# Retention–MoBA layer: transposing the first four heads' attention probabilities with VectorE 32×32 blocks and a DRAM round trip, and regrouping the later attention stages

A Trainium2 kernel in raw Bass, reviewed for correctness before it was run.

## The reference

~~~python
import math
import jax, jax.numpy as jnp
from jax import lax
import numpy as np
D_MODEL = 1024
BATCH = 1
SEQ = 256
DEPTH = 1
RET_HEADS = 4
RET_QK_DIM = 64
RET_V_DIM = 128
RET_CHUNK = 128
RET_WIDTH = RET_HEADS * RET_V_DIM
MOBA_HEADS = 8
MOBA_HEAD_DIM = 64
MOBA_WIDTH = MOBA_HEADS * MOBA_HEAD_DIM
MOBA_BLOCK = 256
MOBA_TOPK = 3
MOBA_QBLOCK = 64
REL_BUCKETS = 32
REL_MAX_DIST = 128
D_FF = -(-8 * D_MODEL // (3 * 256)) * 256
MIX_WIDTH = RET_WIDTH + MOBA_WIDTH
IN_COLS = 2 * RET_HEADS * RET_QK_DIM + 2 * RET_WIDTH + 3 * MOBA_WIDTH
EPS = 1e-6
ROPE_BASE = 10000.0
kernel_name = "hybrid_retention_moba_sandwich_block"
def rmsnorm(x, g):
    xf = x.astype(jnp.float32)
    y = xf * lax.rsqrt(jnp.mean(xf * xf, axis=-1, keepdims=True) + EPS)
    return (y * g.astype(jnp.float32)).astype(x.dtype)
def head_rmsnorm(x):
    xf = x.astype(jnp.float32)
    return (xf * lax.rsqrt(jnp.mean(xf * xf, axis=-1, keepdims=True) + EPS)).astype(x.dtype)
def rotary(x):
    s, d = x.shape[1], x.shape[-1]
    half = d // 2
    inv_freq = ROPE_BASE ** (-jnp.arange(half, dtype=jnp.float32) / half)
    ang = jnp.arange(s, dtype=jnp.float32)[:, None] * inv_freq[None, :]
    cos = jnp.cos(ang)[None, :, None, :]
    sin = jnp.sin(ang)[None, :, None, :]
    xf = x.astype(jnp.float32)
    x1, x2 = xf[..., :half], xf[..., half:]
    return jnp.concatenate([x1 * cos - x2 * sin, x2 * cos + x1 * sin], axis=-1).astype(x.dtype)
def t5_bucket(rel):
    n = jnp.maximum(rel, 0)
    max_exact = REL_BUCKETS // 2
    is_small = n < max_exact
    nf = jnp.maximum(n, 1).astype(jnp.float32)
    large = max_exact + (jnp.log(nf / max_exact) / math.log(REL_MAX_DIST / max_exact)
                         * (REL_BUCKETS - max_exact)).astype(jnp.int32)
    large = jnp.minimum(large, REL_BUCKETS - 1)
    return jnp.where(is_small, n, large)
def retention(q, k, v):
    b, s, h, dk = q.shape
    dv = v.shape[-1]
    c = RET_CHUNK
    n = s // c
    def to_chunks(t):
        return t.astype(jnp.float32).reshape(b, n, c, h, t.shape[-1]).transpose(1, 0, 3, 2, 4)
    qc, kc, vc = to_chunks(q), to_chunks(k), to_chunks(v)
    log_gamma = jnp.log1p(-jnp.exp(jnp.linspace(math.log(1.0 / 32), math.log(1.0 / 512), RET_HEADS)))
    log_gamma = log_gamma.astype(jnp.float32)
    idx = jnp.arange(c, dtype=jnp.float32)
    diff = idx[:, None] - idx[None, :]
    intra_decay = jnp.where(diff >= 0, jnp.exp(jnp.maximum(diff, 0.0)[None] * log_gamma[:, None, None]), 0.0)
    q_decay = jnp.exp((idx + 1.0)[None, :] * log_gamma[:, None])
    k_decay = jnp.exp((c - 1.0 - idx)[None, :] * log_gamma[:, None])
    chunk_decay = jnp.exp(c * log_gamma)
    def step(state, inp):
        qi, ki, vi = inp
        scores = jnp.einsum('bhid,bhjd->bhij', qi, ki) * intra_decay[None]
        o = jnp.einsum('bhij,bhje->bhie', scores, vi)
        o = o + jnp.einsum('bhid,bhde->bhie', qi * q_decay[None, :, :, None], state)
        new_state = state * chunk_decay[None, :, None, None] + jnp.einsum(
            'bhjd,bhje->bhde', ki * k_decay[None, :, :, None], vi)
        return new_state, o
    state0 = jnp.zeros((b, h, dk, dv), jnp.float32)
    _, o = lax.scan(step, state0, (qc, kc, vc))
    return o.transpose(1, 0, 3, 2, 4).reshape(b, s, h, dv).astype(v.dtype)
def moba_attention(q, k, v, rel_bias):
    b, s, h, d = q.shape
    bs = MOBA_BLOCK
    nb = -(-s // bs)
    sp = nb * bs
    pad = sp - s
    def prep(t):
        return jnp.pad(t, ((0, 0), (0, pad), (0, 0), (0, 0))).transpose(0, 2, 1, 3)
    q, k, v = prep(q), prep(k), prep(v)
    kb = k.reshape(b, h, nb, bs, d)
    vb = v.reshape(b, h, nb, bs, d)
    k_mean = jnp.mean(kb.astype(jnp.float32), axis=3)
    gate = jnp.einsum('bhsd,bhnd->bhsn', q.astype(jnp.float32), k_mean)
    q_blk = jnp.arange(sp) // bs
    fully_past = jnp.arange(nb)[None, :] < q_blk[:, None]
    gate = jnp.where(fully_past[None, None], gate, -jnp.inf)
    topk = min(MOBA_TOPK, nb)
    vals, sel = lax.top_k(gate, topk)
    valid = jnp.isfinite(vals)
    sel = jnp.where(valid, sel, 0)
    bias_t = rel_bias.T.astype(jnp.float32)
    scale = d ** -0.5
    bi = jnp.arange(b)[:, None, None, None]
    hi = jnp.arange(h)[None, :, None, None]
    kidx = jnp.arange(bs)
    def query_block(start):
        qs = lax.dynamic_slice_in_dim(q, start, MOBA_QBLOCK, axis=2)
        sel_b = lax.dynamic_slice_in_dim(sel, start, MOBA_QBLOCK, axis=2)
        valid_b = lax.dynamic_slice_in_dim(valid, start, MOBA_QBLOCK, axis=2)
        qp = start + jnp.arange(MOBA_QBLOCK)
        k_sel = kb[bi, hi, sel_b]
        v_sel = vb[bi, hi, sel_b]
        s_sel = jnp.einsum('bhqd,bhqnkd->bhqnk', qs, k_sel).astype(jnp.float32) * scale
        kp_sel = sel_b[..., None] * bs + kidx
        bias_sel = bias_t[hi[..., None], t5_bucket(qp[None, None, :, None, None] - kp_sel)]
        s_sel = jnp.where(valid_b[..., None], s_sel + bias_sel, -jnp.inf)
        own = start // bs
        k_own = lax.dynamic_index_in_dim(kb, own, axis=2, keepdims=False)
        v_own = lax.dynamic_index_in_dim(vb, own, axis=2, keepdims=False)
        s_own = jnp.einsum('bhqd,bhkd->bhqk', qs, k_own).astype(jnp.float32) * scale
        rel_own = qp[:, None] - (own * bs + kidx)[None, :]
        bias_own = bias_t[:, t5_bucket(rel_own)]
        s_own = jnp.where(rel_own[None, None] >= 0, s_own + bias_own[None], -jnp.inf)
        logits = jnp.concatenate([s_sel.reshape(b, h, MOBA_QBLOCK, topk * bs), s_own], axis=-1)
        p = jax.nn.softmax(logits, axis=-1).astype(v.dtype)
        p_sel = p[..., :topk * bs].reshape(b, h, MOBA_QBLOCK, topk, bs)
        p_own = p[..., topk * bs:]
        return (jnp.einsum('bhqnk,bhqnkd->bhqd', p_sel, v_sel)
                + jnp.einsum('bhqk,bhkd->bhqd', p_own, v_own))
    starts = jnp.arange(sp // MOBA_QBLOCK) * MOBA_QBLOCK
    o = lax.map(query_block, starts)
    o = o.transpose(1, 2, 0, 3, 4).reshape(b, h, sp, d)[:, :, :s]
    return o.transpose(0, 2, 1, 3)
def setup_inputs(seed: int = 0) -> dict:
    key = jax.random.key(seed)
    ks = jax.random.split(key, 12)
    f32 = jnp.float32
    def w(k, shape, fan_in):
        return jax.random.normal(k, shape, f32) * fan_in ** -0.5
    def gain(k):
        return 1.0 + 0.02 * jax.random.normal(k, (DEPTH, D_MODEL), f32)
    return {
        "x": jax.random.normal(ks[0], (BATCH, SEQ, D_MODEL), f32),
        "w_in": w(ks[1], (DEPTH, D_MODEL, IN_COLS), D_MODEL),
        "w_out": w(ks[2], (DEPTH, MIX_WIDTH, D_MODEL), MIX_WIDTH),
        "pre_mix_norm": gain(ks[3]),
        "post_mix_norm": gain(ks[4]),
        "pre_ffn_norm": gain(ks[5]),
        "post_ffn_norm": gain(ks[6]),
        "rel_bias": 0.5 * jax.random.normal(ks[7], (REL_BUCKETS, MOBA_HEADS), f32),
        "w_gate": w(ks[8], (DEPTH, D_MODEL, D_FF), D_MODEL),
        "w_up": w(ks[9], (DEPTH, D_MODEL, D_FF), D_MODEL),
        "w_down": w(ks[10], (DEPTH, D_FF, D_MODEL), D_FF),
    }
def reference(x, w_in, w_out, pre_mix_norm, post_mix_norm, pre_ffn_norm, post_ffn_norm,
              rel_bias, w_gate, w_up, w_down):
    b, s, _ = x.shape
    sizes = [RET_HEADS * RET_QK_DIM, RET_HEADS * RET_QK_DIM, RET_WIDTH, RET_WIDTH,
             MOBA_WIDTH, MOBA_WIDTH, MOBA_WIDTH]
    split_at = np.cumsum(sizes)[:-1].tolist()
    for layer in range(DEPTH):
        h = rmsnorm(x, pre_mix_norm[layer])
        proj = h @ w_in[layer]
        rq, rk, rv, rg, mq, mk, mv = jnp.split(proj, split_at, axis=-1)
        rq = rotary(rq.reshape(b, s, RET_HEADS, RET_QK_DIM))
        rk = rotary(rk.reshape(b, s, RET_HEADS, RET_QK_DIM)) * (RET_QK_DIM ** -0.5)
        rv = rv.reshape(b, s, RET_HEADS, RET_V_DIM)
        ret = head_rmsnorm(retention(rq, rk, rv)).reshape(b, s, RET_WIDTH)
        ret = jax.nn.silu(rg) * ret
        moba = moba_attention(mq.reshape(b, s, MOBA_HEADS, MOBA_HEAD_DIM),
                              mk.reshape(b, s, MOBA_HEADS, MOBA_HEAD_DIM),
                              mv.reshape(b, s, MOBA_HEADS, MOBA_HEAD_DIM),
                              rel_bias).reshape(b, s, MOBA_WIDTH)
        mix = jnp.concatenate([ret, moba], axis=-1) @ w_out[layer]
        x = x + rmsnorm(mix, post_mix_norm[layer])
        h = rmsnorm(x, pre_ffn_norm[layer])
        f = (jax.nn.silu(h @ w_gate[layer]) * (h @ w_up[layer])) @ w_down[layer]
        x = x + rmsnorm(f, post_ffn_norm[layer])
    return x
_drawn_inputs = setup_inputs
def setup_inputs(seed=0):
    import zlib
    import numpy as np
    out = dict(_drawn_inputs(seed))
    spreads = {}
    factors = {'post_mix_norm': 3.484, 'pre_ffn_norm': 3.235, 'post_ffn_norm': 4.753}
    for name, (base, spread) in spreads.items():
        noise = np.random.default_rng([zlib.crc32(name.encode()), seed]).standard_normal(out[name].shape)
        drawn = base * np.exp(spread * noise) if base else spread * noise
        out[name] = __import__('jax').numpy.asarray(drawn.astype(out[name].dtype))
    for name, factor in factors.items():
        out[name] = (out[name] * factor).astype(out[name].dtype)
    return out
~~~

## The kernel before

This version passed the check below.

Parts that the change does not touch are left out, as marked.

~~~python
import math
from contextlib import ExitStack
import numpy as np
import concourse.bass as bass
from concourse import mybir
F32 = mybir.dt.float32
F32R = mybir.dt.float32r
BF16 = mybir.dt.bfloat16
ALU = mybir.AluOpType
ACT = mybir.ActivationFunctionType
AX_X = mybir.AxisListType.X
P = 128
D = 1024
S = 256
NT = S // P
NK = D // P
RH, RD, RV = 4, 64, 128
MH, MD = 8, 64
MB = MH * MD // P
IN_COLS = 2 * RH * RD + 2 * RH * RV + 3 * MH * MD
DFF = -(-8 * D // (3 * 256)) * 256
EPS = 1e-6
BUCKETS, MAX_DIST = 32, 128
CW = 512
UNIT = 1024
RQK_COL, RV_COL, RG_COL, MQ_COL, MK_COL, MV_COL = range(6)
ORDER = [MQ_COL, MK_COL, MV_COL, RQK_COL, RV_COL, RG_COL]
NG = IN_COLS // CW
UPG = NK * CW // UNIT
KPU = UNIT // CW
N_IN = NG * UPG
WOUT_K = [4, 5, 6, 7, 0, 1, 2, 3]
N_OUT = len(WOUT_K)
FG = 256
NF = DFF // FG
GU = NK * 2 * FG // UNIT
DN = FG * D // (P * UNIT)
PER = GU + DN
RAW = 6
RING = 8
DRING = 4
HALVED = 4
WARM = 10
LEAD = 4
LO_UNITS = {15: [], 16: [], 17: [], 18: [19, 20], 19: [21, 22], 20: [23, 24]}
HI_UNITS = {19: [], 20: [23, 24]}
MASKED = 1e30
B, Q = 32, 4
REV = 2 * P + S // 2
QK_T, S0, RQK_T = 9, 10, 18
RS_U = 20
RPV_SLOT = {21: [0, 1], 22: [2, 3]}
FOURS = [10, 14]
FOURS_T = [13, 18]
FOURS_PV = [14, 20]
EVAC = [15, 21]
EVAC_LO = [17, 21]
XG_U = 22
def backwards(ap):
    *outer, (step, n) = [list(d) for d in ap.ap]
    return bass.AP(ap.tensor, ap.offset + (n - 1) * step, [*outer, [-step, n]])
def hybrid_layer(nc, xt, x, g_post_mix, g_pre_ffn, g_post_ffn, rel_bias,
                 w_in, w_out, w_gu, w_dn, ident_c, rope_c, decay_c, bucket_c, bias_row, h_rows, out):
    with ExitStack() as ctx:
        def sb(name, shape, dt=F32, scope=ctx):
            return scope.enter_context(nc.sbuf_tensor(name, shape, dt))
        def sem(name):
            return ctx.enter_context(nc.semaphore(name))
        raw = sb("raw", [P, RAW, UNIT])
        w_hi = sb("w_hi", [P, RING, UNIT], F32R)
        w_lo = sb("w_lo", [P, RING, UNIT], F32R)
        a_hi = sb("a_hi", [P, NK, S], F32R)
# ... lines 73 to 90 left out
        RET_ = 4
        FACTORS = [(what, t) for what in (X_, RET_, MIX_, X1_, F_) for t in range(NT)]
        with ExitStack() as attn:
            rv = sb("rv", [P, NT, CW], scope=attn)
            decay = sb("decay", [P, RH, 3 * P], scope=attn)
            rope = sb("rope", [P, NT, 3, RD // 2], scope=attn)
            lmin = sb("lmin", [P, NT, MH], scope=attn)
            esum = sb("esum", [P, NT, MH], scope=attn)
            erec = sb("erec", [P, NT, MH], scope=attn)
            rms4 = sb("rms4", [P, NT, RH], scope=attn)
            rs4 = sb("rs4", [P, NT, RH], scope=attn)
            with ExitStack() as early:
                qn = sb("qn", [P, NT, CW], scope=early)
                kn = sb("kn", [P, NT, CW], scope=early)
                xT = sb("xT", [P, NK + NK * S], scope=early)
                rel = sb("rel", [BUCKETS + 1, MH], scope=early)
                bucket = sb("bucket", [BUCKETS + 1, REV], scope=early)
                brow = sb("brow", [MH, REV], scope=early)
            with ExitStack() as late:
                rot = sb("rot", [P, NT, CW], scope=late)
                rqk = sb("rqk", [P, RH + RH // 2, S], scope=late)
                rs = sb("rs", [P, RH, 3 * P], scope=late)
                with ExitStack() as mid:
                    bias = sb("bias", [P, MH, S], scope=mid)
                    qT = sb("qT", [P, MB, S], scope=mid)
                    kT = sb("kT", [P, MB, S], scope=mid)
                    pr = sb("pr", [P, 4, 3 * P], scope=mid)
                    pT = sb("pT", [P, 4, 3 * P], scope=mid)
                with ExitStack() as tail:
                    ret = sb("ret", [P, NT, CW], scope=tail)
                    gate = sb("gate", [P, NT, CW], scope=tail)
                    mix = sb("mix", [P, NT, D], scope=tail)
        with ExitStack() as ffn:
            d_hi = sb("d_hi", [P, DRING, UNIT], F32R, scope=ffn)
            d_lo = sb("d_lo", [P, DRING, UNIT], F32R, scope=ffn)
            h_hi = sb("h_hi", [P, NT, DN, P], F32R, scope=ffn)
            h_lo = sb("h_lo", [P, NT, DN, P], F32R, scope=ffn)
            sil = sb("sil", [P, NT, FG], scope=ffn)
# ... lines 129 to 133 left out
        bank01 = ctx.enter_context(nc.psum_tensor("bank01", [P, 2, CW], F32))
        bank23 = ctx.enter_context(nc.psum_tensor("bank23", [P, 2, CW], F32))
        bank45 = ctx.enter_context(nc.psum_tensor("bank45", [P, 2, CW], F32))
        bank67 = ctx.enter_context(nc.psum_tensor("bank67", [P, 2, CW], F32))
        pj = [bank01, bank23]
        wk = bank45
        po = bank67
        ro = bank01
        pm = [bank67, bank23]
        ph = bank45
        def pg(g0):
            return bank45 if g0 % 2 else bank01
        pt = {0: bank01, NF - 1: bank45}
        pf = [bank67, bank23]
# ... lines 148 to 181 left out
        k_nat = sem("k_nat")
        v_nat = sem("v_nat")
        pn_ready = sem("pn_ready")
        ahead_hi = sem("ahead_hi")
        ahead_lo = sem("ahead_lo")
        rv_nat = sem("rv_nat")
        rot_ready = sem("rot_ready")
# ... lines 189 to 191 left out
        r_turned = sem("r_turned")
        qT_ready = sem("qT_ready")
        kT_ready = sem("kT_ready")
        qT_odd = sem("qT_odd")
        kT_odd = sem("kT_odd")
        rT_ready = sem("rT_ready")
        s_done = sem("s_done")
        l_ready = sem("l_ready")
        p_ready = sem("p_ready")
        pt_done = sem("pt_done")
        pT_ready = sem("pT_ready")
        pv_done = sem("pv_done")
        rs_done = sem("rs_done")
        rs_ready = sem("rs_ready")
        ro_done = sem("ro_done")
        sq4_done = sem("sq4_done")
        ret_ready = sem("ret_ready")
        mix_ready = sem("mix_ready")
        mix_turned = sem("mix_turned")
# ... lines 211 to 235 left out
        def gu_n(g, s):
            return N_IN + N_OUT + GU + PER * (g - 1) + s
        def dn_n(g, j):
            if isinstance(g, int) and g == NF - 1:
                return N_IN + N_OUT + GU + PER * g + j
            return N_IN + N_OUT + GU + PER * g + GU + j
        assert PER == RAW
        def score_bank(h):
            n, j = divmod(h, 4)
            return (pj[1 - n] if j < 2 else wk)[:, j % 2, :]
        H = P // 2
        def from_half(banks, half):
            return banks[:, half, :].rearrange("p (t b i) -> p t b i", b=MB, i=H)
        def by_half(dst, half):
            return dst[:, :, :].rearrange("p b (t f i) -> p t b f i", f=2, i=H)[:, :, :, half, :]
        def turned_halves(h):
            banks = wk if h % 4 < 2 else po
            return banks[:, :, h % 2 * 3 * H:(h % 2 + 1) * 3 * H].rearrange("p f (n i) -> p n f i", i=H)
        def retention_bank(h):
            return [wk[:, 0, :], wk[:, 1, :], po[:, 0, :], ro[:, 0, :]][h]
        def po_heads(j):
            return po[:, j, :].rearrange("p (n i) -> p n i", i=P)
        def turned_heads(m, j):
            return m[:, 4 + 2 * j:6 + 2 * j, :].rearrange("p b (t i) -> p (b t) i", i=P)
        def gain(k):
            return xT[:, k:k + 1]
        def x_block(k):
            return xT[:, NK + k * S:NK + (k + 1) * S]
        def wait_x_block(eng, k):
            if k == 0:
# ... lines 266 to 270 left out
        def wait_factor(eng, what, t):
            eng.wait_ge(rstd_ready, FACTORS.index((what, t)) + 1)
        def wait_projection(eng, group, t):
            if t == 0:
# ... lines 275 to 294 left out
        def _(sp):
            def load(n, slot, src):
                if not (isinstance(n, int) and n < RAW):
                    sp.wait_ge(lo_ready, n - RAW + 1)
                sp.dma_start(raw[:, slot, :], src).then_inc(raw_loaded[slot], 16)
            def load_x(k0, k1, done):
                a, b = (NK + k0 * S if k0 else 0), NK + k1 * S
                sp.dma_start(xT[:, a:b], xt[:, a:b]).then_inc(done, 16)
            for n in range(N_IN):
                if 5 <= n < 5 + NT:
                    sp.dma_start(xs[:, n - 5, :], x[(n - 5) * P:(n - 4) * P, :]).then_inc(x_loaded[n - 5], 16)
                if n == 6:
                    sp.dma_start(ident[:, :], ident_c).then_inc(ident_loaded, 16)
                if n < HALVED:
                    for i in range(KPU):
                        sp.dma_start(raw[:, n, i * CW:(i + 1) * CW], w_in[n][:, i * CW:(i + 1) * CW]
                                     ).then_inc(raw_half[n] if i == 0 else raw_loaded[n], 16)
                        if n == 0:
                            load_x(i, i + 1, xt_first if i == 0 else xt_loaded[0])
                        elif i == 0:
                            load_x(KPU * n, KPU * (n + 1), xt_loaded[n])
                elif n < NK // KPU:
                    load_x(KPU * n, KPU * (n + 1), xt_loaded[n])
                    load(n, n % RAW, w_in[n])
                else:
                    load(n, n % RAW, w_in[n])
                if n == 12:
                    sp.dma_start(rope[:, :, :, :], rope_c).then_inc(rope_loaded, 16)
                if n == 15:
                    sp.dma_start(decay[:, :, :], decay_c).then_inc(decay_loaded, 16)
                if n == 16:
                    sp.dma_start(gp[:, :], g_pre_ffn.broadcast_to([P, D])).then_inc(gp_loaded, 16)
                if n == 18:
                    sp.dma_start(gm[:, :], g_post_mix.broadcast_to([P, D])).then_inc(gm_loaded, 16)
            for i in range(N_OUT):
                load(N_IN + i, (N_IN + i) % RAW, w_out[i])
            base = N_IN + N_OUT
            for s in range(GU):
                load(base + s, (base + s) % RAW, w_gu[s])
            def store_squares(g):
                sp.wait_ge(sq_ready, NT * g)
                sp.dma_start(h_rows, hid_sq[:, :, :, :].rearrange("p q t c -> p q (t c)")).then_inc(sq_stored, 16)
            def load_turned(g):
                sp.wait_ge(sq_stored, 16 * g)
                row = NT * DN * B
                for q in range(Q):
                    sp.dma_start(hid_T[q * B:(q + 1) * B, :, :, :].rearrange("p q n i -> p q (n i)"),
                                 bass.AP(h_rows.tensor, q * row, [[Q * row, B], [B * Q * row, Q], [1, row]])
                                 ).then_inc(hT_loaded, 16)
            def group(g, n0):
                for s in range(GU):
                    load(gu_n(g, s), (n0 + s) % RAW, w_gu[GU * g + s])
                if not (isinstance(g, int) and g <= 2):
                    store_squares(g - 2)
                for j in range(DN):
                    load(dn_n(g - 1, j), (n0 + GU + j) % RAW, w_dn[DN * (g - 1) + j])
                if not (isinstance(g, int) and g <= 2):
                    load_turned(g - 2)
            group(1, gu_n(1, 0))
            group(2, gu_n(2, 0))
            sp.wait_ge(gu_done, 1)
            sp.dma_start(gf[:, :], g_post_ffn.broadcast_to([P, D])).then_inc(gf_loaded, 16)
            with sp.Fori(3, NF - 1, 2) as g:
                group(g, gu_n(3, 0))
                group(g + 1, gu_n(4, 0))
            store_squares(NF - 2)
            for j in range(DN):
                load(dn_n(NF - 1, j), dn_n(NF - 1, j) % RAW, w_dn[DN * (NF - 1) + j])
            load_turned(NF - 2)
            for t in range(NT):
                for c in range(2):
                    sp.wait_ge(res_ready, 2 * t + c + 1)
                    sp.dma_start(out[t * P:(t + 1) * P, c * CW:(c + 1) * CW],
                                 res[:, t, c * CW:(c + 1) * CW]).then_inc(out_stored, 16)
            sp.wait_ge(out_stored, 16 * 2 * NT)
        @block.gpsimd
        def _(pool):
# ... lines 372 to 381 left out
            pool.wait_ge(brow_ready, 1)
            pool.dma_start(bias_row, brow[:, :]).then_inc(brow_stored, 16)
            for i in range(NT):
                factor(i)
            pool.wait_ge(brow_stored, 16)
            pool.wait_ge(x_lo, NK)
            pool.dma_start(bias[:, :, :], bass.AP(bias_row.tensor, 0, [[1, P], [REV, MH], [1, S]])
                           ).then_inc(bias_loaded, 16)
            for what in (RET_, MIX_):
                for t in range(NT):
                    factor(FACTORS.index((what, t)))
            for c in range(2):
                cols = slice(c * CW, (c + 1) * CW)
# ... lines 395 to 397 left out
            for t in range(NT):
                factor(FACTORS.index((X1_, t)))
            for t in range(NT):
                factor(FACTORS.index((F_, t)))
        @block.scalar
        def _(act):
# ... lines 404 to 409 left out
            def squares(what, t, c, src):
# ... lines 411 to 413 left out
                act.activation(junk[:, 0:CW], src, ACT.Square, scale=1.0 / math.sqrt(D),
                               accum_out=ms[:, what, t, c:c + 1]).then_inc(sq_done, 1)
            act.dma_start(bucket[:, :], bucket_c).then_inc(rel_loaded, 16)
            act.dma_start(rel[0:BUCKETS, :], rel_bias).then_inc(rel_loaded, 16)
            act.wait_ge(half_ready, 1)
# ... lines 419 to 430 left out
                    act.activation(a_hi[:, k, :], x_block(k), ACT.Copy, scale=gain(k)).then_inc(x_hi, 1)
            def rows_out(dst, group, scale, done):
                for t in range(NT):
                    wait_projection(act, group, t)
                    act.activation(dst[:, t, :], pj[group % 2][:, t, :], ACT.Copy,
                                   scale=scale(t)).then_inc(done, 1)
            def r_x(t):
                return rstd[:, X_, t:t + 1]
            for u in range(N_IN):
                if u in EVAC:
                    j = EVAC.index(u)
                    act.wait_ge(pv_done, 4 * j + 4)
                    act.activation(turned_heads(m_hi, j), backwards(po_heads(j)), ACT.Copy
                                   ).then_inc(ahead_hi, 1)
                for h in range(u - 1 - S0, u + 3 - S0) if u - 1 in FOURS else ():
                    act.wait_ge(l_ready, h + 1)
                    for t, (a, b) in enumerate([(0, P), (P, 3 * P)]):
                        act.activation(pr[:, h % 4, a:b], pr[:, h % 4, a:b], ACT.Exp,
                                       bias=lmin[:, t, h:h + 1], scale=-1.0,
                                       accum_out=esum[:, t, h:h + 1]).then_inc(p_ready, 1)
                if u == QK_T + 1:
                    act.wait_ge(q_turned, 1)
                    act.activation(by_half(qT, 1), backwards(from_half(wk, 0)), ACT.Copy).then_inc(qT_ready, 1)
                    act.wait_ge(k_turned, 1)
                    act.activation(by_half(kT, 0), from_half(po, 0), ACT.Copy).then_inc(kT_ready, 1)
                if u == RQK_T + 1:
                    act.wait_ge(r_turned, 1)
                    for f in range(2):
                        act.activation(rqk[:, 0:RH, :].rearrange("p b (t f i) -> p t b f i", f=2, i=H)[:, :, :, f, :],
                                       bank23[:, f, :].rearrange("p (t b i) -> p t b i", b=RH, i=H), ACT.Copy
                                       ).then_inc(rT_ready, 1)
                if u - 1 in FOURS_T:
                    n = FOURS_T.index(u - 1)
                    for h in range(4 * n, 4 * n + 4):
                        act.wait_ge(pt_done, h // 2 * 2 + 2)
                        if n == 1:
                            act.wait_ge(pv_done, 4)
                        act.activation(pT[:, h % 4, :].rearrange("p (n f i) -> p n f i", f=2, i=H),
                                       turned_halves(h), ACT.Copy).then_inc(pT_ready, 1)
                if u == UPG:
                    act.wait_ge(nq_ready, 1)
                    wait_factor(act, X_, NT - 1)
                    rows_out(qn, 0, lambda t: nq[:, t:t + 1], q_nat)
                if u == 2 * UPG:
                    rows_out(kn, 1, r_x, k_nat)
                if u == 3 * UPG:
                    rows_out(v, 2, r_x, v_nat)
                if u == 5 * UPG:
                    rows_out(rv, 4, r_x, rv_nat)
                for n in HI_UNITS.get(u, [u + LEAD]):
                    hi_in(n)
                if u == 0:
                    act.wait_ge(brow_done, 1)
                    act.activation(brow[:, :], wk[0:MH, 0, 0:REV], ACT.Copy).then_inc(brow_ready, 1)
                if u < NT:
                    act.wait_ge(w_used, 1)
# ... lines 487 to 489 left out
                if u == XG_U + 1:
                    act.wait_ge(ro_done, RH)
                    for t in range(NT):
                        act.activation(ret[:, t, :], ro[:, t, :], ACT.Square, scale=1.0 / math.sqrt(RV)
                                       ).then_inc(sq4_done, 1)
            for t in range(NT):
                wait_projection(act, NG - 1, t)
                act.activation(gate[:, t, :], pj[1][:, t, :], ACT.Silu, scale=r_x(t)).then_inc(gate_ready, 1)
            for n in range(N_IN + LEAD, N_IN + N_OUT):
                hi_in(n)
            for t, b in ((0, 1), (1, 0)):
                act.wait_ge(mix_turned, t + 1)
                act.activation(m_hi[:, 0:4, t * P:(t + 1) * P],
                               wk[:, b, :].rearrange("p (b i) -> p b i", i=P), ACT.Copy
                               ).then_inc(mhi_ready, 1)
            for s in range(GU):
# ... lines 506 to 598 left out
        def _(dve):
# ... lines 600 to 624 left out
            def rotary(t):
# ... lines 626 to 630 left out
                def table(i, n):
                    return rope[:, t, i:i + 1, :].broadcast_to([P, n, half])
                wait_projection(dve, 3, t)
                dve.scalar_tensor_tensor(out=rot[:, t, :].rearrange("p (n d) -> p n d", d=half), in0=src,
# ... lines 635 to 640 left out
                dve.wait_ge(rot_ready, t + 1)
            def ahead_low(j):
                dve.wait_ge(ahead_hi, j + 1)
                dve.tensor_tensor(turned_heads(m_lo, j), backwards(po_heads(j)),
                                  turned_heads(m_hi, j).bitcast(F32), ALU.subtract
                                  ).then_inc(ahead_lo, 1)
            def logits(h):
                dve.wait_ge(s_done, h + 1)
                if h >= 4:
                    dve.wait_ge(pt_done, h - 3)
                for t, (a, b) in enumerate([(0, P), (P, 3 * P)]):
                    ins = dve.tensor_tensor_reduce(out=pr[:, h % 4, a:b], in0=score_bank(h)[:, a:b],
                                                   in1=bias[:, h, P - t * P:S], scale=1.0,
                                                   scalar=3.0e38, op0=ALU.add, op1=ALU.min,
                                                   accum_out=lmin[:, t, h:h + 1])
                ins.then_inc(l_ready, 1)
            for u in range(N_IN):
                if u == QK_T:
                    dve.wait_ge(q_turned, 1)
                    dve.tensor_copy(by_half(qT, 0), backwards(from_half(wk, 1))).then_inc(qT_odd, 1)
                    dve.wait_ge(k_turned, 1)
                    dve.tensor_copy(by_half(kT, 1), from_half(po, 1)).then_inc(kT_odd, 1)
                if u - 1 in FOURS:
                    if u == S0 + 1:
# ... lines 665 to 669 left out
                for h in scaled_heads:
                    dve.wait_ge(p_ready, NT * (h + 1))
                    small(dve.reciprocal(erec[:, :, h:h + 1], esum[:, :, h:h + 1]))
                    for t, (a, b) in enumerate([(0, P), (P, 3 * P)]):
                        dve.tensor_scalar(pr[:, h % 4, a:b], pr[:, h % 4, a:b], erec[:, t, h:h + 1], None,
                                          ALU.mult).then_inc(pn_ready, 1)
                if u == 4 * UPG:
                    dve.wait_ge(rope_loaded, 16)
                    rotary(0)
                if u == 4 * UPG + 1:
                    rotary(1)
                if u == EVAC_LO[0]:
                    ahead_low(0)
                if u <= RS_U:
                    for n in LO_UNITS.get(u, [u + LEAD]):
                        lo_in(n)
                if u < NT:
                    factor(X_, u, 2 * u + 2)
                if u == NT:
                    wait_factor(dve, X_, NT - 1)
                    dve.tensor_scalar(nq[:, :], rstd[:, X_, :], -1.0 / math.sqrt(MD), None, ALU.mult
                                      ).then_inc(nq_ready, 1)
                for h in range(RH) if u == RS_U + 1 else ():
                    if h == 0:
                        dve.wait_ge(decay_loaded, 16)
                    dve.wait_ge(rs_done, h + 1)
                    dve.tensor_tensor(rs[:, h, :], retention_bank(h)[:, 0:3 * P], decay[:, h, :],
                                      ALU.mult).then_inc(rs_ready, 1)
                if u > RS_U:
                    lo_in(u + LEAD)
                if u == EVAC_LO[1]:
                    ahead_low(1)
                if u == XG_U:
                    dve.wait_ge(gp_loaded, 16)
                    dve.wait_ge(pv_done, MH)
                    for t in range(NT):
                        dve.wait_ge(x_loaded[t], 16)
                        dve.tensor_tensor(xg[:, t, :], xs[:, t, :], gp[:, :], ALU.mult
                                          ).then_inc(xg_ready, 1)
                if u == XG_U + 1:
                    for t in range(NT):
# ... lines 711 to 716 left out
                    for t in range(NT):
                        wait_factor(dve, RET_, t)
                        dve.tensor_tensor(ret[:, t, :].rearrange("p (h e) -> p h e", e=RV),
                                          ro[:, t, :].rearrange("p (h e) -> p h e", e=RV),
                                          rs4[:, t, :].unsqueeze(2).broadcast_to([P, RH, RV]),
                                          ALU.mult).then_inc(ret_ready, 1)
            for t in range(NT):
                dve.wait_ge(gate_ready, t + 1)
                dve.wait_ge(ret_ready, t + 1)
                dve.tensor_tensor(mix[:, t, 0:CW], ret[:, t, :], gate[:, t, :], ALU.mult
                                  ).then_inc(mix_ready, 1)
            for n in range(N_IN + LEAD, N_IN + N_OUT):
                lo_in(n)
            dve.wait_ge(gm_loaded, 16)
            dve.wait_ge(xg_ready, NT)
            dve.tensor_tensor(gp[:, :], gm[:, :], gp[:, :], ALU.mult).then_inc(xg_ready, 1)
            for t, b in ((0, 1), (1, 0)):
                dve.wait_ge(mhi_ready, t + 1)
                dve.tensor_tensor(m_lo[:, 0:4, t * P:(t + 1) * P],
                                  wk[:, b, :].rearrange("p (b i) -> p b i", i=P),
                                  m_hi[:, 0:4, t * P:(t + 1) * P].bitcast(F32), ALU.subtract
                                  ).then_inc(mlo_ready, 1)
# ... lines 739 to 874 left out
        def _(pe):
# ... lines 876 to 890 left out
            def turn_all(banks, src, done):
                for t in range(NT):
                    for b in range(MB):
                        ins = turn_halves(banks[:, :, (t * MB + b) * H:(t * MB + b + 1) * H],
                                          src[:, t, b * P:(b + 1) * P])
                ins.then_inc(done, 1)
            ones = nc.const_aps.tensor(1.0, (P, CW), BF16)
            for _ in range(WARM):
                pe.matmul(bank67[:, 0, :], ones[:, 0:P], ones, start=True, stop=True)
            def bias_row_product():
                pe.wait_ge(rel_one, 1)
                pe.wait_ge(rel_loaded, 32)
                pe.matmul(wk[0:MH, 0, 0:REV], rel[:, :], bucket[:, :], start=True, stop=True
                          ).then_inc(brow_done, 1)
            def first_unit(u):
# ... lines 906 to 925 left out
            for u in range(N_IN):
# ... lines 927 to 931 left out
                for t in range(0 if u < HALVED else NT):
                    if s == 0:
                        if g == 2:
                            pe.wait_ge(q_nat, t + 1)
                        if g == 3:
                            pe.wait_ge(l_ready, 2)
                        if g == 4:
                            pe.wait_ge(l_ready, 6)
                        if g == 5:
                            pe.wait_ge(rT_ready, NT)
# ... lines 942 to 953 left out
                if u == QK_T:
                    pe.wait_ge(ident_loaded, 16)
                    pe.wait_ge(brow_ready, 1)
                    pe.wait_ge(q_nat, NT)
                    turn_all(wk, qn, q_turned)
                    pe.wait_ge(k_nat, NT)
                    turn_all(po, kn, k_turned)
                if u in FOURS:
                    n = FOURS.index(u)
                    pe.wait_ge(qT_ready, 1)
                    pe.wait_ge(qT_odd, 1)
                    pe.wait_ge(kT_ready, 1)
                    pe.wait_ge(kT_odd, 1)
                    if n == 1:
                        pe.wait_ge(pT_ready, 4)
                    for b in (2 * n, 2 * n + 1):
                        for t, keys in enumerate([slice(0, P), slice(0, S)]):
                            cols = slice(t * P, (2 * t + 1) * P)
                            for odd in range(2):
                                rows = slice(64 * odd, 64 * odd + 64)
                                ins = pe.matmul(score_bank(2 * b + odd)[:, cols], qT[rows, b, tile(t)],
                                                kT[rows, b, keys], start=True, stop=True)
                                if t == 1:
                                    ins.then_inc(s_done, 1)
                if u in FOURS_T:
                    n = FOURS_T.index(u)
                    pe.wait_ge(l_ready, 4 * n + 4)
                    for h in range(4 * n, 4 * n + 4):
                        if h == 6:
                            pe.wait_ge(ahead_lo, 1)
                        pe.wait_ge(pn_ready, NT * (h + 1))
                        for i in range(3):
                            ins = turn_halves(turned_halves(h)[:, i, :, :], pr[:, h % 4, i * P:(i + 1) * P])
                        ins.then_inc(pt_done, 1)
                if u == RQK_T:
                    for t in range(NT):
                        pe.wait_ge(rot_ready, t + 1)
                        for b in range(RH):
                            ins = turn_halves(bank23[:, :, (t * RH + b) * H:(t * RH + b + 1) * H],
                                              rot[:, t, b * P:(b + 1) * P])
                    ins.then_inc(r_turned, 1)
                if u == RS_U:
                    pe.wait_ge(rT_ready, NT)
                    pe.wait_ge(pT_ready, MH)
                    pe.wait_ge(ahead_lo, 1)
                    pe.wait_ge(rv_nat, NT)
                    for b in range(RH // 2):
                        for t, toks in enumerate([slice(0, S), slice(P, S)]):
                            for odd in range(2):
                                rows = slice(64 * odd, 64 * odd + 64)
                                ins = pe.matmul(retention_bank(2 * b + odd)[:, 2 * t * P:(2 + t) * P],
                                                rqk[rows, RH // 2 + b, tile(t)], rqk[rows, b, toks],
                                                start=True, stop=True)
                                if t == 1:
                                    ins.then_inc(rs_done, 1)
                if u in FOURS_PV:
                    n = FOURS_PV.index(u)
                    if n == 0:
                        pe.wait_ge(v_nat, NT)
                    pe.wait_ge(pT_ready, 4 * n + 4)
                    for b in (2 * n, 2 * n + 1):
                        for t in range(NT):
                            for odd in range(2):
                                rows = slice(64 * odd, 64 * odd + 64)
                                h = 2 * b + odd
                                ins = pe.matmul(po[rows, n, b % 2 * S + t * P:(b % 2 + 1) * S],
                                                v[:, t, h * MD:(h + 1) * MD], pT[:, h % 4, 2 * t * P:(t + 2) * P],
                                                start=(t == 0), stop=(t == 1))
                                if t == 1:
                                    ins.then_inc(pv_done, 1)
                for h in RPV_SLOT.get(u, []):
                    cols = slice(h * RV, (h + 1) * RV)
                    pe.wait_ge(rs_ready, RH)
                    pe.matmul(ro[:, 0, cols], rs[:, h, 0:P], rv[:, 0, cols], start=True, stop=True)
                    pe.matmul(ro[:, 1, cols], rs[:, h, P:2 * P], rv[:, 0, cols], start=True, stop=False)
                    pe.matmul(ro[:, 1, cols], rs[:, h, 2 * P:3 * P], rv[:, 1, cols],
                              start=False, stop=True).then_inc(ro_done, 1)
            def mixer(t, part, c, between=None):
                for i in range(4 * part, 4 * part + 4):
# ... lines 1033 to 1041 left out
                    if between and i == 4 * part + 1:
                        between()
                return ins
            for t, b in ((0, 1), (1, 0)):
                if t == 0:
                    pe.wait_ge(ahead_lo, 2)
                else:
                    pe.wait_ge(gate_ready, NT)
                for c in range(2):
                    mixer(t, 0, c)
                pe.wait_ge(mix_ready, t + 1)
                turn(wk[:, b, :], mix[:, t, 0:CW], 4, mix_turned)
            pe.wait_ge(mlo_ready, 1)
            for c in range(2):
# ... lines 1056 to 1131 left out
def _bucket(n):
    exact = BUCKETS // 2
    far = exact + (np.log(np.maximum(n, 1).astype(np.float32) / np.float32(exact))
                   / np.float32(math.log(MAX_DIST / exact)) * np.float32(BUCKETS - exact)).astype(np.int32)
    return np.where(n < exact, n, np.minimum(far, BUCKETS - 1))
def _constants():
    ident = np.eye(P, dtype=np.float32)
# ... lines 1139 to 1152 left out
    bucket[BUCKETS, ~past] = MASKED
    return {"ident_c": ident, "rope_c": rope, "decay_c": decay, "bucket_c": bucket}
def _laid_out(i):
    def a(name):
        return np.asarray(i[name])
    x = a("x")[0]
    w_in = a("w_in")[0].reshape(UPG, KPU, P, NG, CW)[:, :, :, ORDER]
    gate = a("w_gate")[0].reshape(GU, KPU, P, NF, FG)
    up = a("w_up")[0].reshape(GU, KPU, P, NF, FG)
    w_down = a("w_down")[0]
    in_squares = w_down[FG:FG * (NF - 1)].reshape(NF - 2, Q, DN, B, D).transpose(0, 2, 1, 3, 4)
    return {
        "xt": np.concatenate([a("pre_mix_norm")[0].reshape(NK, P).T,
                              x.T.reshape(NK, P, S).transpose(1, 0, 2).reshape(P, NK * S)], 1),
# ... lines 1167 to 1170 left out
        "rel_bias": a("rel_bias"),
        "w_in": w_in.transpose(3, 0, 2, 1, 4).reshape(N_IN, P, UNIT),
        "w_out": a("w_out")[0].reshape(NK, P, D)[WOUT_K],
        "w_gu": np.stack([gate, up], 4).transpose(3, 0, 2, 1, 4, 5).reshape(NF * GU, P, UNIT),
        "w_dn": np.concatenate([w_down[:FG].reshape(DN, P, D), in_squares.reshape(DN * (NF - 2), P, D),
                                w_down[FG * (NF - 1):].reshape(DN, P, D)]),
    }
def kernel(**inputs):
    import concourse.bacc as bacc
    from concourse.bass_utils import run_bass_kernel_spmd
    arrays = {k: np.ascontiguousarray(v) for k, v in {**_laid_out(inputs), **_constants()}.items()}
    nc = bacc.Bacc("TRN2", target_bir_lowering=False, num_devices=1)
    args = {k: nc.dram_tensor(f"in_{k}", v.shape, mybir.dt.from_np(v.dtype), kind="ExternalInput").ap()
            for k, v in arrays.items()}
    args["bias_row"] = nc.dram_tensor("bias_row", (MH, REV), F32, kind="Internal").ap()
    args["h_rows"] = nc.dram_tensor("h_rows", (P, Q, NT * DN * B), F32, kind="Internal").ap()
    args["out"] = nc.dram_tensor("out", (S, D), F32, kind="ExternalOutput").ap()
    hybrid_layer(nc, **args)
    r = run_bass_kernel_spmd(nc, [{f"in_{k}": v for k, v in arrays.items()}], core_ids=[0])
    return r.results[0]["out"].reshape(1, S, D)
~~~

## The change

The change takes the transposes of the first four MoBA heads' probabilities off TensorE. VectorE transposes 32×32 blocks into `pr_sq`, a view of the idle `pT`. One DMA stores them to `p_rows`, and four more bring them back into `pT_first` with keys on the partitions. Heads 4 to 7 keep the TensorE transpose, and all eight probability–value products now run together at `RS_U`. The evacuation of `po` moves to `EVAC_U`, and the retention scores move from `po` to the two banks of `ro`.

~~~diff
--- before.py
+++ after.py
@@ -50,18 +50,16 @@
 QK_T, S0, RQK_T = 9, 10, 18
 RS_U = 20
 RPV_SLOT = {21: [0, 1], 22: [2, 3]}
 FOURS = [10, 14]
-FOURS_T = [13, 18]
-FOURS_PV = [14, 20]
-EVAC = [15, 21]
-EVAC_LO = [17, 21]
+SQ_T, FOURS_T = 13, 18
+EVAC_U = 21
 XG_U = 22
 def backwards(ap):
     *outer, (step, n) = [list(d) for d in ap.ap]
     return bass.AP(ap.tensor, ap.offset + (n - 1) * step, [*outer, [-step, n]])
 def hybrid_layer(nc, xt, x, g_post_mix, g_pre_ffn, g_post_ffn, rel_bias,
-                 w_in, w_out, w_gu, w_dn, ident_c, rope_c, decay_c, bucket_c, bias_row, h_rows, out):
+                 w_in, w_out, w_gu, w_dn, ident_c, rope_c, decay_c, bucket_c, bias_row, h_rows, p_rows, out):
     with ExitStack() as ctx:
         def sb(name, shape, dt=F32, scope=ctx):
             return scope.enter_context(nc.sbuf_tensor(name, shape, dt))
         def sem(name):
@@ -115,8 +113,9 @@
                     qT = sb("qT", [P, MB, S], scope=mid)
                     kT = sb("kT", [P, MB, S], scope=mid)
                     pr = sb("pr", [P, 4, 3 * P], scope=mid)
                     pT = sb("pT", [P, 4, 3 * P], scope=mid)
+                    pT_first = sb("pT_first", [P, Q, 4, 3, B], scope=mid)
                 with ExitStack() as tail:
                     ret = sb("ret", [P, NT, CW], scope=tail)
                     gate = sb("gate", [P, NT, CW], scope=tail)
                     mix = sb("mix", [P, NT, D], scope=tail)
@@ -197,8 +196,11 @@
         rT_ready = sem("rT_ready")
         s_done = sem("s_done")
         l_ready = sem("l_ready")
         p_ready = sem("p_ready")
+        pr_sq_ready = sem("pr_sq_ready")
+        pr_sq_stored = sem("pr_sq_stored")
+        pT_loaded = sem("pT_loaded")
         pt_done = sem("pt_done")
         pT_ready = sem("pT_ready")
         pv_done = sem("pv_done")
         rs_done = sem("rs_done")
@@ -247,13 +249,18 @@
         def from_half(banks, half):
             return banks[:, half, :].rearrange("p (t b i) -> p t b i", b=MB, i=H)
         def by_half(dst, half):
             return dst[:, :, :].rearrange("p b (t f i) -> p t b f i", f=2, i=H)[:, :, :, half, :]
+        pr_sq = pT[:, :, :].rearrange("p h c -> p (h c)").rearrange("p (q h i c) -> p q h i c", q=Q, h=4, i=3)
+        def probabilities(h, t):
+            if h < 4:
+                return pT_first[:, :, h, 2 * t:2 + t, :].rearrange("p q i c -> p i q c")
+            return pT[:, h % 4, 2 * t * P:(t + 2) * P]
         def turned_halves(h):
             banks = wk if h % 4 < 2 else po
             return banks[:, :, h % 2 * 3 * H:(h % 2 + 1) * 3 * H].rearrange("p f (n i) -> p n f i", i=H)
         def retention_bank(h):
-            return [wk[:, 0, :], wk[:, 1, :], po[:, 0, :], ro[:, 0, :]][h]
+            return [wk[:, 0, :], wk[:, 1, :], ro[:, 0, :], ro[:, 1, :]][h]
         def po_heads(j):
             return po[:, j, :].rearrange("p (n i) -> p n i", i=P)
         def turned_heads(m, j):
             return m[:, 4 + 2 * j:6 + 2 * j, :].rearrange("p b (t i) -> p (b t) i", i=P)
@@ -317,8 +324,18 @@
                     load_x(KPU * n, KPU * (n + 1), xt_loaded[n])
                     load(n, n % RAW, w_in[n])
                 else:
                     load(n, n % RAW, w_in[n])
+                if n == SQ_T + LEAD + 4:
+                    sp.wait_ge(pr_sq_ready, 4)
+                    sp.dma_start(p_rows, pr_sq.rearrange("p q h i c -> p q (h i c)")).then_inc(pr_sq_stored, 16)
+                if n == SQ_T + LEAD + 6:
+                    sp.wait_ge(pr_sq_stored, 16)
+                    row = 4 * 3 * B
+                    for q in range(Q):
+                        sp.dma_start(pT_first[q * B:(q + 1) * B].rearrange("p q h i c -> p q (h i c)"),
+                                     bass.AP(p_rows.tensor, q * row, [[Q * row, B], [B * Q * row, Q], [1, row]])
+                                     ).then_inc(pT_loaded, 16)
                 if n == 12:
                     sp.dma_start(rope[:, :, :, :], rope_c).then_inc(rope_loaded, 16)
                 if n == 15:
                     sp.dma_start(decay[:, :, :], decay_c).then_inc(decay_loaded, 16)
@@ -436,10 +453,9 @@
                                    scale=scale(t)).then_inc(done, 1)
             def r_x(t):
                 return rstd[:, X_, t:t + 1]
             for u in range(N_IN):
-                if u in EVAC:
-                    j = EVAC.index(u)
+                for j in range(2) if u == EVAC_U else ():
                     act.wait_ge(pv_done, 4 * j + 4)
                     act.activation(turned_heads(m_hi, j), backwards(po_heads(j)), ACT.Copy
                                    ).then_inc(ahead_hi, 1)
                 for h in range(u - 1 - S0, u + 3 - S0) if u - 1 in FOURS else ():
@@ -458,14 +474,12 @@
                     for f in range(2):
                         act.activation(rqk[:, 0:RH, :].rearrange("p b (t f i) -> p t b f i", f=2, i=H)[:, :, :, f, :],
                                        bank23[:, f, :].rearrange("p (t b i) -> p t b i", b=RH, i=H), ACT.Copy
                                        ).then_inc(rT_ready, 1)
-                if u - 1 in FOURS_T:
-                    n = FOURS_T.index(u - 1)
-                    for h in range(4 * n, 4 * n + 4):
-                        act.wait_ge(pt_done, h // 2 * 2 + 2)
-                        if n == 1:
-                            act.wait_ge(pv_done, 4)
+                if u - 1 == FOURS_T:
+                    act.wait_ge(pr_sq_stored, 16)
+                    for h in range(4, MH):
+                        act.wait_ge(pt_done, h // 2 * 2 - 2)
                         act.activation(pT[:, h % 4, :].rearrange("p (n f i) -> p n f i", f=2, i=H),
                                        turned_halves(h), ACT.Copy).then_inc(pT_ready, 1)
                 if u == UPG:
                     act.wait_ge(nq_ready, 1)
@@ -646,9 +660,9 @@
                                   ).then_inc(ahead_lo, 1)
             def logits(h):
                 dve.wait_ge(s_done, h + 1)
                 if h >= 4:
-                    dve.wait_ge(pt_done, h - 3)
+                    dve.wait_ge(pr_sq_ready, h - 3)
                 for t, (a, b) in enumerate([(0, P), (P, 3 * P)]):
                     ins = dve.tensor_tensor_reduce(out=pr[:, h % 4, a:b], in0=score_bank(h)[:, a:b],
                                                    in1=bias[:, h, P - t * P:S], scale=1.0,
                                                    scalar=3.0e38, op0=ALU.add, op1=ALU.min,
@@ -677,10 +691,12 @@
                     dve.wait_ge(rope_loaded, 16)
                     rotary(0)
                 if u == 4 * UPG + 1:
                     rotary(1)
-                if u == EVAC_LO[0]:
-                    ahead_low(0)
+                for h in range(4) if u == SQ_T else ():
+                    dve.wait_ge(pn_ready, NT * (h + 1))
+                    dve.transpose(pr_sq[:, :, h, :, :].rearrange("p q i c -> p i q c"),
+                                  pr[:, h, :].rearrange("p (i q c) -> p i q c", i=3, q=Q)).then_inc(pr_sq_ready, 1)
                 if u <= RS_U:
                     for n in LO_UNITS.get(u, [u + LEAD]):
                         lo_in(n)
                 if u < NT:
@@ -696,10 +712,10 @@
                     dve.tensor_tensor(rs[:, h, :], retention_bank(h)[:, 0:3 * P], decay[:, h, :],
                                       ALU.mult).then_inc(rs_ready, 1)
                 if u > RS_U:
                     lo_in(u + LEAD)
-                if u == EVAC_LO[1]:
-                    ahead_low(1)
+                for j in range(2) if u == EVAC_U else ():
+                    ahead_low(j)
                 if u == XG_U:
                     dve.wait_ge(gp_loaded, 16)
                     dve.wait_ge(pv_done, MH)
                     for t in range(NT):
@@ -964,9 +980,10 @@
                     pe.wait_ge(qT_odd, 1)
                     pe.wait_ge(kT_ready, 1)
                     pe.wait_ge(kT_odd, 1)
                     if n == 1:
-                        pe.wait_ge(pT_ready, 4)
+                        pe.wait_ge(l_ready, 4)
+                        pe.wait_ge(v_nat, NT)
                     for b in (2 * n, 2 * n + 1):
                         for t, keys in enumerate([slice(0, P), slice(0, S)]):
                             cols = slice(t * P, (2 * t + 1) * P)
                             for odd in range(2):
@@ -974,14 +991,11 @@
                                 ins = pe.matmul(score_bank(2 * b + odd)[:, cols], qT[rows, b, tile(t)],
                                                 kT[rows, b, keys], start=True, stop=True)
                                 if t == 1:
                                     ins.then_inc(s_done, 1)
-                if u in FOURS_T:
-                    n = FOURS_T.index(u)
-                    pe.wait_ge(l_ready, 4 * n + 4)
-                    for h in range(4 * n, 4 * n + 4):
-                        if h == 6:
-                            pe.wait_ge(ahead_lo, 1)
+                if u == FOURS_T:
+                    pe.wait_ge(l_ready, MH)
+                    for h in range(4, MH):
                         pe.wait_ge(pn_ready, NT * (h + 1))
                         for i in range(3):
                             ins = turn_halves(turned_halves(h)[:, i, :, :], pr[:, h % 4, i * P:(i + 1) * P])
                         ins.then_inc(pt_done, 1)
@@ -993,10 +1007,9 @@
                                               rot[:, t, b * P:(b + 1) * P])
                     ins.then_inc(r_turned, 1)
                 if u == RS_U:
                     pe.wait_ge(rT_ready, NT)
-                    pe.wait_ge(pT_ready, MH)
-                    pe.wait_ge(ahead_lo, 1)
+                    pe.wait_ge(pT_ready, 4)
                     pe.wait_ge(rv_nat, NT)
                     for b in range(RH // 2):
                         for t, toks in enumerate([slice(0, S), slice(P, S)]):
                             for odd in range(2):
@@ -1005,20 +1018,18 @@
                                                 rqk[rows, RH // 2 + b, tile(t)], rqk[rows, b, toks],
                                                 start=True, stop=True)
                                 if t == 1:
                                     ins.then_inc(rs_done, 1)
-                if u in FOURS_PV:
-                    n = FOURS_PV.index(u)
-                    if n == 0:
-                        pe.wait_ge(v_nat, NT)
-                    pe.wait_ge(pT_ready, 4 * n + 4)
-                    for b in (2 * n, 2 * n + 1):
+                if u == RS_U:
+                    pe.wait_ge(v_nat, NT)
+                    pe.wait_ge(pT_loaded, 16 * Q)
+                    for b in range(MB):
                         for t in range(NT):
                             for odd in range(2):
                                 rows = slice(64 * odd, 64 * odd + 64)
                                 h = 2 * b + odd
-                                ins = pe.matmul(po[rows, n, b % 2 * S + t * P:(b % 2 + 1) * S],
-                                                v[:, t, h * MD:(h + 1) * MD], pT[:, h % 4, 2 * t * P:(t + 2) * P],
+                                ins = pe.matmul(po[rows, b // 2, b % 2 * S + t * P:(b % 2 + 1) * S],
+                                                v[:, t, h * MD:(h + 1) * MD], probabilities(h, t),
                                                 start=(t == 0), stop=(t == 1))
                                 if t == 1:
                                     ins.then_inc(pv_done, 1)
                 for h in RPV_SLOT.get(u, []):
@@ -1183,8 +1194,9 @@
     args = {k: nc.dram_tensor(f"in_{k}", v.shape, mybir.dt.from_np(v.dtype), kind="ExternalInput").ap()
             for k, v in arrays.items()}
     args["bias_row"] = nc.dram_tensor("bias_row", (MH, REV), F32, kind="Internal").ap()
     args["h_rows"] = nc.dram_tensor("h_rows", (P, Q, NT * DN * B), F32, kind="Internal").ap()
+    args["p_rows"] = nc.dram_tensor("p_rows", (P, Q, 4 * 3 * B), F32, kind="Internal").ap()
     args["out"] = nc.dram_tensor("out", (S, D), F32, kind="ExternalOutput").ap()
     hybrid_layer(nc, **args)
     r = run_bass_kernel_spmd(nc, [{f"in_{k}": v for k, v in arrays.items()}], core_ids=[0])
     return r.results[0]["out"].reshape(1, S, D)
~~~

## The check

The check is the build for the chip, then a run in the instruction-level simulator with its race detector on. The run must end, and the outputs must be finite and agree with the reference within bounds. The ways it can end:

A. it passes
B. a data race: two accesses to the same memory (SBUF, PSUM or DRAM) that nothing orders, a PSUM bank conflict among them
C. a semaphore race: a wait that different increments can meet, or an increment or clear that is not ordered with a wait and can change what the wait sees
D. deadlock or hang: instructions wait on each other for ever, whether the build finds the cycle, the simulator stops, or the run times out
E. NaN or inf turns up in an output or on the way
F. wrong values: finite, but they differ from the reference by more than the check allows
G. a read of memory that was never written or still holds another tile's data, or an access out of bounds
H. the build refuses the kernel: no space, an operand or instruction that the hardware rules do not allow, or a check of the builder such as low-precision accumulation
I. the chip stops the program with an error

## The review, before the run

**Layout of the new path.** The VectorE transpose gives `pr_sq[32R+c, q, h, i, c'] = pr[32R+c', h, 128i+32q+c]`.
- The load AP `[[Q * row, B], [B * Q * row, Q], [1, row]]` at offset `q * row`, with row 384, puts this at `pT_first[32q+c, R, h, i, c']`. The partition is the key, and (R, c') is the query row.
- `probabilities` reorders to (i, q, c). It takes blocks 0:2 for t=0 (256 columns) and 2:3 for t=1 (128 columns), matching the `po` slices.
- The reversed query order is unchanged, so `backwards(po_heads(j))` still fits. All of `pT_first` is written.

**`pr`.** The transposes wait `pn_ready, NT * (h + 1)`. `logits(h>=4)` waits `pr_sq_ready, h - 3` before overwriting the slot. Safe.

**`pT` as `pr_sq`.** VectorE writes it and SP stores after `pr_sq_ready, 4`. ScalarE overwrites it only after `pr_sq_stored, 16`. TensorE no longer reads it early. Safe.

**DRAM and `pT_first`.** The loads wait `pr_sq_stored, 16`. Four loads add 64, and TensorE waits `16 * Q` = 64. `pT_first` sits past the `early` overlay (about 19 KiB against 38 KiB and more), so no earlier tenant owns it.

**PSUM.**
- Heads 4 and 5 score into bank01 after `v_nat, NT`, and heads 6 and 7 into `wk` after `l_ready, 4`. Both replace the old `pT_ready` wait.
- Transposes of heads 4 to 7 write `wk` after `l_ready, MH`. They write `po`, free since `kT_ready`/`kT_odd`.
- `pt_done` now totals 4, and ScalarE waits 2, 2, 4, 4. It reads `wk` while TensorE writes `po`, so the banks differ.
- Retention scores use `wk` and `ro` after `pT_ready, 4` and `rv_nat, NT`. The two row tiles go to different banks. The next writes to `ro` wait `rs_ready, RH`.
- Products fill bank 6, then bank 7. `pv_done` 4 and 8 match `4 * j + 4`. `start=True` for b=1 clears the bits of a group already finished.
- VectorE reads bank j after `ahead_hi, j + 1`, while ScalarE may read the other bank. The mixer waits `ahead_lo, 2` before reusing bank67.

**Deadlock.**
- SP blocks after load 21 until VectorE reaches u=13, which needs raw units only through 16.
- Loads 22 and 23 need `lo_ready` 17 and 18, reached at u=12 and u=13. The reload is at n=23, inside `range(N_IN)`.
- TensorE at u=20 needs that reload, which does not depend on u=20.
- ScalarE at u=21 waits `pv_done` before `hi_in(25)`, and VectorE's `lo_in(25)` follows. There is no cycle.
- The transposes must come after `scaled_heads` for heads 0 to 3. Its condition is not shown. The old TensorE step at u=13 waited on the same counts, and this loop precedes the transposes in the body, so u=12 or 13 works.

**Operands.** The moving operand has three free dimensions (2, 4, 32), within a three-dimensional pattern. The transpose has three (3, 4, 32) on each side. Both assume the builder accepts them against a flat output or input.

**Numerics.** The transpose moves fp32 bits and the sums are unchanged.

**Least trust: SBUF space.** `pT_first` adds 6 KiB to `mid`, making the attention scope 11 + 16 + 34 = 61 KiB. The always-live tensors come to roughly 146 to 149 KiB: `raw` 24, weight rings 64, `a`/`m` pairs 32, rows and gains about 24, and scratch. The Trainium skill's SBUF page gives about 208 KiB usable, so this is close, and part of the list is not shown. Placing `pr_sq` inside `pT` rather than in a new buffer suggests the budget was counted.

Chances: A 70%, B 5%, C 1%, D 5%, E 1%, F 4%, G 2%, H 11%, I 1%.

Forecast: A

## The result

The version failed with a data race.

~~~text
PsumBankConflict: PSUM bank conflict (core 0): PE WRITE(bank23) and the earlier DVE READ(bank23) both use PSUM bank 3, partitions 0-31, and nothing orders them: the earlier instruction is DVE instruction #103 and engine PE is only synchronized with DVE instructions through #100. Two engines may not access one 2048-byte PSUM bank within the same 32-partition quadrant at the same time, reads included and whether or not their bytes overlap (here partitions 0-127 on DVE and 0-127 on PE): the bank is one single-ported RAM per partition and the hardware does not arbitrate. On trn2 the NEFF runs to completion and NRT reports TRAINIUM_NC_ERROR_TYPE_PSUM_COLLISION (NRT_EXEC_COMPLETED_WITH_ERR, code 1004), a colliding read can return corrupted data and a colliding Activation or DVE write is mostly dropped; measured for every pairing of a PE write, an Activation read or write and a DVE read or write in one block, clean across quadrants and across banks. Order the two with a semaphore wait, or put them on different banks. (neuron-cc's scheduler fences such pairs, in a pass concourse does not run; Tile serializes the accesses to each PSUM bank.)
Prior Instruction I-997 : DVE TensorScalarPtr out=[dt.float32@junk_set+32:[[512, 128], [64, 8], [1, 32]]] in=[dt.float32@bank23_set+512:[[1024, 128], [64, 8], [1, 32]], dt.float32@rstd_set+1:[[8, 128], [1, 1]], dt.float32@rope_set+128:[[192, 128], [0, 8], [1, 32]]] op0=AluOpType.mult reverse0=False op1=AluOpType.mult reverse1=False apply_transpose=False is_tensor_scalar_addr=False is_scalar_tensor_tensor=True is_tensor_tensor_scan=False negate_second_output=False  update:S[stat]++1
Current Instruction I-1695 :  PE Matmult out=[dt.float32@bank23_set+512:[[1024, 128], [1, 64]]] in=[dt.float32@ident_set+8256:[[128, 64], [1, 64]], dt.float32@rot_set+65536:[[1024, 64], [1, 128]]] start_tensor_calc=True stop_tensor_calc=True is_transpose=True tile_size=(64, 128) tile_position=(64, 0) 
~~~

## The repair

A later version passed the same check. Against the failing version:

~~~diff
--- before.py
+++ after.py
@@ -994,20 +994,20 @@
                                     ins.then_inc(s_done, 1)
                 if u == FOURS_T:
                     pe.wait_ge(l_ready, MH)
                     for h in range(4, MH):
                         pe.wait_ge(pn_ready, NT * (h + 1))
                         for i in range(3):
                             ins = turn_halves(turned_halves(h)[:, i, :, :], pr[:, h % 4, i * P:(i + 1) * P])
                         ins.then_inc(pt_done, 1)
                 if u == RQK_T:
+                    pe.wait_ge(rot_ready, NT)
                     for t in range(NT):
-                        pe.wait_ge(rot_ready, t + 1)
                         for b in range(RH):
                             ins = turn_halves(bank23[:, :, (t * RH + b) * H:(t * RH + b + 1) * H],
                                               rot[:, t, b * P:(b + 1) * P])
                     ins.then_inc(r_turned, 1)
                 if u == RS_U:
                     pe.wait_ge(rT_ready, NT)
                     pe.wait_ge(pT_ready, 4)
                     pe.wait_ge(rv_nat, NT)
                     for b in range(RH // 2):
~~~

## Why

**The fault.** `pj = [bank01, bank23]`, and the projection of group 3 (`RQK_COL`) sits in `bank23`: tokens 0–127 in half 0 (bank 2), tokens 128–255 in half 1 (bank 3). VectorE consumes it with `rotary(0)` at `u == 4 * UPG` and `rotary(1)` at `u == 4 * UPG + 1`. `UPG` is 8·512/1024 = 4, so these are trips 16 and 17.

TensorE writes the turned result back into the same two banks at `u == RQK_T`, trip 18. For each `t` it does `pe.wait_ge(rot_ready, t + 1)` and then `turn_halves(bank23[:, :, ...], ...)`. That slice takes both halves. The index `t` chooses columns within a bank, not the bank. So the blocks of t=0 already write bank 3, while their wait covers only `rotary(0)`.

**The message fits this.**
- The earlier VectorE instruction reads `bank23_set+512`, which is half 1, with `rstd_set+1` and `rope_set+128`. One `t` of `rope` is 96 elements, so 128 is t=1, table 1. This is part of `rotary(1)`.
- The TensorE write goes to `bank23_set+512` from `rot_set+65536`. A partition row of `rot` is 1024 elements, so this is partition 64, column 0: t=0, b=0, the second half of the first pair.
- TensorE knows VectorE only "through #100", and the read is #103.

**Why the earlier kernel passed.** Before trip 18's `RQK_T` step, TensorE met `if h == 6: pe.wait_ge(ahead_lo, 1)` in the `FOURS_T` step of the same trip. VectorE raised that count in `ahead_low(0)` at `EVAC_LO[0] = 17`, which stands after `rotary(1)` in the loop body. The wait protected `po` by intent of its place, but it also put TensorE behind every read of `rotary(1)`. The change moved `ahead_low` to trip 21 and deleted the wait.

Nothing else covers the gap. Unit 18's low part is made at trip 14 (`u + LEAD`), and `LO_UNITS` is empty for 15, 16 and 17, so a wait for that unit's low part does not reach `rotary(1)`. The `l_ready` and `pn_ready` waits did not reach #103 either, by the tool's own count.

**The repair.** It hoists one wait, `pe.wait_ge(rot_ready, NT)`, above the loop and drops the per-`t` wait. A count of 2 comes from `rotary(1)`, so TensorE writes neither bank until both halves have been read. This cures the order; it does not hide the check. It adds no cycle: the failing version already waited for that count in the same step, before its t=1 transposes, and the t=0 transposes raise no count of their own that `rotary(1)` could wait for (`r_turned` is raised after both). Every changed line of the repair belongs to the cure. The deleted `ahead_lo` waits were not put back, and the repaired version passed without them.

**Not settled.** The message does not say which instruction #100 is. The end of `rotary(0)` fits. The cost of the later start of the t=0 transposes is not measured.

## On a chip

Yes, if the two overlap or swap on the chip: the Trainium skill's PSUM page says a TensorE write and a VectorE read of one bank and quadrant raise `PSUM_COLLISION` (status 1004) and the reader mostly gets wrong data. By the code the bytes overlap too: the t=0 blocks fill columns 0–255 of bank 3, which `rotary(1)` reads, so an early TensorE would destroy part of the query/key projection. How often the timing would allow it is not run.

## The review in hindsight

The forecast A was wrong; a data race had 5%. The gap is in the PSUM list: "Transposes of heads 4 to 7 write `wk` after `l_ready, MH`. They write `po`, free since `kT_ready`/`kT_odd`." What these sentences say of `wk` and `po` was not contradicted. But for the removed `pe.wait_ge(ahead_lo, 1)` they ask whether `po` is still safe, and not what else TensorE learned about VectorE from it.

The list covers bank01, `wk`, `po`, `ro` and bank67, but never `bank23`, which TensorE writes in the very next step of the same trip. The unchanged lines there would have shown it: `pe.wait_ge(rot_ready, t + 1)` before a slice `bank23[:, :, ...]` that takes both halves.

The source operand of `rotary` is among the lines left out. Still, `wait_projection(dve, 3, t)` together with `pj[group % 2][:, t, :]` in `rows_out` points to `bank23[:, t, :]`, so t=1 is bank 3. Comparing trip 17 of VectorE (`rotary(1)`, then the old `ahead_low(0)`) with trip 18 of TensorE shows what the deleted wait had ordered.

The review's checks of the transposed layout, the DRAM round trip, the semaphore counts and SBUF space were not contradicted: the repaired version keeps all of them and passed.

## What to carry to other kernels

When a wait is deleted or its increment moved later, list everything the producer had done before that increment, and look for later accesses on the waiting engine that relied on it, not only the buffer the wait seems to guard. Check unchanged steps that follow the deleted wait as carefully as changed ones. Where a loop writes PSUM, work out which banks each trip touches: if the index picks columns and the slice spans two banks, the first trip needs the readers of both banks finished.
